# A change to a kernel

A Trainium2 kernel in raw Bass. Each change is traced through the code before it is run; then its result is given, and at the end why.

## The inputs

From the reference program:

~~~python
D_MODEL = 2048
BATCH = 1
SEQ = 256
DEPTH = 1
HEAD_DIM = 128
N_MLSTM_HEADS = D_MODEL // 2 // HEAD_DIM
N_RET_HEADS = D_MODEL // 2 // HEAD_DIM
D_MLSTM = N_MLSTM_HEADS * HEAD_DIM
D_RET = N_RET_HEADS * HEAD_DIM
D_MIX = D_MLSTM + D_RET
D_PROJ = 4 * D_MLSTM + 2 * N_MLSTM_HEADS + 4 * D_RET
CHUNK = 128
CONV_WIDTH = 4
ROPE_BASE = 10000.0
D_FF = -(-(8 * D_MODEL) // (3 * 256)) * 256
NORM_EPS = 1e-6
kernel_name = "hybrid_mlstm_retention_sandwich_block"
SPLITS = list(np.cumsum([D_MLSTM, D_MLSTM, D_MLSTM, D_MLSTM, N_MLSTM_HEADS, N_MLSTM_HEADS, D_RET, D_RET, D_RET]))
_drawn_inputs = setup_inputs
def setup_inputs(seed: int = 0) -> dict:
    key = jax.random.key(seed)
    ks = jax.random.split(key, 20)
    f32 = jnp.float32
    def nrm(k, shape, scale):
        return jax.random.normal(k, shape, f32) * scale
    def gain(k, shape):
        return 1.0 + 0.02 * jax.random.normal(k, shape, f32)
    x = jax.random.normal(ks[0], (BATCH, SEQ, D_MODEL), f32)
    start = jax.random.randint(ks[1], (BATCH, 1), 0, 1024, dtype=jnp.int32)
    positions = (start + jnp.arange(SEQ, dtype=jnp.int32)[None, :]).astype(jnp.int32)
    b_fgate = jnp.linspace(3.0, 6.0, N_MLSTM_HEADS, dtype=f32)[None, :] + nrm(ks[7], (DEPTH, N_MLSTM_HEADS), 0.01)
    return {
        "x": x,
        "positions": positions,
        "g_mix_pre": gain(ks[2], (DEPTH, D_MODEL)),
        "w_in": nrm(ks[3], (DEPTH, D_MODEL, D_PROJ), D_MODEL ** -0.5),
        "conv_w": nrm(ks[4], (DEPTH, CONV_WIDTH, 2 * D_MLSTM), CONV_WIDTH ** -0.5),
        "conv_b": nrm(ks[5], (DEPTH, 2 * D_MLSTM), 0.02),
        "b_igate": nrm(ks[6], (DEPTH, N_MLSTM_HEADS), 0.1),
        "b_fgate": b_fgate,
        "g_mlstm_head": gain(ks[8], (DEPTH, D_MLSTM)),
        "g_ret_head": gain(ks[9], (DEPTH, D_RET)),
        "w_out": nrm(ks[10], (DEPTH, D_MIX, D_MODEL), D_MIX ** -0.5),
        "g_mix_post": gain(ks[11], (DEPTH, D_MODEL)),
        "g_ffn_pre": gain(ks[12], (DEPTH, D_MODEL)),
        "w_gate": nrm(ks[13], (DEPTH, D_MODEL, D_FF), D_MODEL ** -0.5),
        "w_up": nrm(ks[14], (DEPTH, D_MODEL, D_FF), D_MODEL ** -0.5),
        "w_down": nrm(ks[15], (DEPTH, D_FF, D_MODEL), D_FF ** -0.5),
        "g_ffn_post": gain(ks[16], (DEPTH, D_MODEL)),
    }
def setup_inputs(seed=0):
    import zlib
    import numpy as np
    out = dict(_drawn_inputs(seed))
    spreads = {}
    factors = {'conv_b': 2.695,
     'b_igate': 148.377,
     'g_mlstm_head': 57.431,
     'g_ret_head': 48.551,
     'g_mix_post': 3.541,
     'g_ffn_pre': 3.496,
     'g_ffn_post': 53.543}
    for name, (base, spread) in spreads.items():
        noise = np.random.default_rng([zlib.crc32(name.encode()), seed]).standard_normal(out[name].shape)
        drawn = base * np.exp(spread * noise) if base else spread * noise
        out[name] = __import__('jax').numpy.asarray(drawn.astype(out[name].dtype))
    for name, factor in factors.items():
        out[name] = (out[name] * factor).astype(out[name].dtype)
    return out
~~~

## The kernel

This version passes the check below. Parts that the changes do not touch are left out, as marked.

~~~python
import math
from contextlib import ExitStack
import numpy as np
import concourse.bass as bass
from concourse import mybir
ALU = mybir.AluOpType
ACT = mybir.ActivationFunctionType
F32 = mybir.dt.float32
F32R = mybir.dt.float32r
I32 = mybir.dt.int32
P = 128
SEQ = 256
D = 2048
HD = 128
HEADS = 8
DH = HEADS * HD
D_FF = 5632
KT = D // P
KF = D_FF // P
TT = SEQ // P
CONV = 4
EPS = 1e-6
SCALE = HD ** -0.5
COL_RET = 4 * DH + 2 * HEADS
SUB = 1024
RAW_CHUNKS = 4
AHEAD = 4
R_V = 0
R_IN = R_V + 4
R_OUT = R_IN + 12
R_FF = R_OUT + 4
PAIRS = D_FF // 256
R_DOWN = R_FF + PAIRS
DOWN_SUBS = KF // 2
N_SUBS = 8 * R_DOWN + 4 * DOWN_SUBS
SPLIT_OUT = 2
E_IN = 4
E_OUT = E_IN + 24
E_FF = E_OUT + 4
E_DOWN = E_FF + 2 * PAIRS
C_GPRE, C_GFFN, C_CONVB, C_GHEAD, C_CONVW = 0, 16, 32, 48, 64
# ... lines 42 to 44 left out
ROUND = 1.5 * 2.0 ** 23
LOG_GAMMA = [math.log(1.0 - 2.0 ** (-5.0 - h)) for h in range(HEADS)]
S_SQ, S_VAR, S_SD, S_RSTD = 0, 2, 4, 6
S_PSQ, S_PSUM, S_PVAR, S_PSD, S_PRSTD = 8, 16, 18, 20, 22
S_SPARE = 24
S_HEAD, S_HEAD_COLS = 32, 16
H_DEN, H_RECIP, H_SQ, H_VAR, H_SD, H_RSTD, H_SCALE = range(0, 14, 2)
def event_of(rnd, unit):
    return 2 * rnd - 4 + unit
def gate_round(group):
    return R_IN + 3 * group + 2
def start_tiles(s):
    return {0: range(4), 2: range(4, 8), AHEAD: range(8, KT)}.get(s, ())
def head_at(rnd, s, first):
    for group in range(4):
        n, odd = divmod(8 * (rnd - gate_round(group)) + s - first, 2)
        if not odd and 0 <= n < 4:
            return 4 * group + n
    return None
def unit_at(rnd, s, lag):
    rnd, s = rnd - (lag > s), (s - lag) % 8
    if R_IN <= rnd < R_OUT and s % 4 == 3:
        return (*divmod(rnd - R_IN, 3), s // 4)
    return None
def hybrid_layer(nc, x, positions, g_mix_pre, w_in, conv_w, conv_b, b_igate, b_fgate, g_mlstm_head,
                 g_ret_head, w_out, g_mix_post, g_ffn_pre, w_gate, w_up, w_down, g_ffn_post,
                 inv_freq, out):
    with ExitStack() as ctx:
        def sb(name, shape, dt=F32, stack=ctx):
            return stack.enter_context(nc.sbuf_tensor(name, shape, dt))
        def sem(name):
            return ctx.enter_context(nc.semaphore(name))
# ... lines 77 to 80 left out
        columns = sb("columns", [P, 2, P])
        ident, coef = columns[:, 0, :], columns[:, 1, :]
        rms_row = columns[:].rearrange("p a c -> p (a c)")
        right = sb("right", [P, 2, SEQ])
        stat = sb("stat", [P, S_HEAD + 2 * S_HEAD_COLS])
        mixer = ExitStack()
        late = ExitStack()
        mixed = sb("mixed", [P, TT, D], stack=late)
        g_post1 = sb("g_post1", [P, D], stack=late)
        late.close()
        decay = sb("decay", [P, 2 * HEADS, 3 * P], stack=mixer)
        v_sb = sb("v_sb", [P, TT, 2 * HEADS, HD + 1], stack=mixer)
        hT = sb("hT", [P, KT, 2 * SEQ], F32R, stack=mixer)
        start = ExitStack()
        h0 = sb("h0", [P, TT, D], stack=start)
        sel = sb("sel", [HEADS, HEADS, P], stack=start)
        sel_r = sb("sel_r", [HEADS, HEADS, P], F32R, stack=start)
        neg_m = sb("neg_m", [HEADS, 2, SEQ], F32R, stack=start)
        rel = sb("rel", [P, 3 * P], stack=start)
        wg = sb("wg", [P, KT, 64], stack=start)
        wg_both = sb("wg_both", [P, KT, 104], F32R, stack=start)
        start.close()
        mixT = sb("mixT", [P, KT, 2 * SEQ], F32R, stack=mixer)
        qT = sb("qT", [P, 4, SEQ], stack=mixer)
        kT = sb("kT", [P, 4, SEQ], stack=mixer)
        gT = sb("gT", [P, 4, SEQ], stack=mixer)
        probs = sb("probs", [P, 3 * P], stack=mixer)
        y = sb("y", [P, 2, TT, HD], stack=mixer)
        pre = sb("pre", [P, 2, SEQ + CONV - 1], stack=mixer)
        cosT = sb("cosT", [P, SEQ], stack=mixer)
        sinT = sb("sinT", [P, SEQ], stack=mixer)
        a_col = sb("a_col", [P, TT, HEADS], stack=mixer)
        floor = sb("floor", [P, TT, 2 * HEADS], stack=mixer)
        vec = sb("vec", [P, 4], stack=mixer)
        mixer.close()
        new = pre[:, :, CONV - 1:]
        spin = gT[:, 0:2, :]
        ffn = ExitStack()
        ffT = sb("ffT", [P, KF, 2 * SEQ], F32R, stack=ffn)
        last = ExitStack()
        ff_out = sb("ff_out", [P, TT, D], stack=last)
        g_post2 = sb("g_post2", [P, D], stack=last)
        last.close()
        h2T = sb("h2T", [P, KT, 2 * SEQ], F32R, stack=ffn)
        ff_g = sb("ff_g", [P, 2, SEQ], stack=ffn)
        ff_u = sb("ff_u", [P, 2, SEQ], stack=ffn)
        ctx.callback(ffn.close)
        def row(n):
            return h0[:, n // 8, (n % 8) * SEQ:(n % 8 + 1) * SEQ]
        R_RIGHT, R_Z, R_ABS, R_EXP, R_LN, R_A, R_F, R_M, R_NEGM, R_NEGROW, R_ONES,\
            R_LEFT_LO, R_RIGHT_LO = range(13)
        bank = ctx.enter_context(nc.psum_tensor("bank", [P, 8, 512], F32))
        B_S, B_PV, B_T = 4, 5, 7
        def acc(pair):
            return bank[:, 2 * pair:2 * pair + 2, :]
        def spread(h):
            return bank[:, 4 + h // 2, (h % 2) * SEQ:(h % 2 + 1) * SEQ]
        def pv_out(a):
            return bank[:, B_PV + a % 2, 0:TT * (HD + 1)].rearrange("p (t c) -> p t c", t=TT)
        raw_full = [sem(f"raw_full{n}") for n in range(RAW_CHUNKS)]
        hi_done = sem("hi_done")
        lo_done = sem("lo_done")
        sub_done = sem("sub_done")
        acc_free = sem("acc_free")
        right_ready = sem("right_ready")
        x_in = [sem(f"x_in{t}") for t in range(TT)]
        small_in = sem("small_in")
        wg_in = sem("wg_in")
        post_in = sem("post_in")
        zeroed = sem("zeroed")
        consts = sem("consts")
        dve_step = sem("dve_step")
        sq_done = sem("sq_done")
# ... lines 154 to 161 left out
        coef_ready = sem("coef_ready")
        wg_rounded = sem("wg_rounded")
        wg_ready = sem("wg_ready")
        gates_full = sem("gates_full")
# ... lines 166 to 179 left out
        pv_done = sem("pv_done")
        den_ready = sem("den_ready")
        recip_ready = sem("recip_ready")
        y_ready = sem("y_ready")
        tile_full = sem("tile_full")
        yT_done = sem("yT_done")
        mix_ready = sem("mix_ready")
        mix_hi = sem("mix_hi")
        mix_lo = sem("mix_lo")
        gate_normed = sem("gate_normed")
        silu_done = sem("silu_done")
        gate_scaled = sem("gate_scaled")
        rms_spread = sem("rms_spread")
        ff_ready = sem("ff_ready")
        ff_hi = sem("ff_hi")
        ff_lo = sem("ff_lo")
        stored = sem("stored")
        SMALL = 16 * 10
        CONSTS = 8
        V_HEADS = TT
        V_POST1 = V_HEADS + 2 * HEADS + 1
        V_NORM2 = V_POST1 + TT
        V_POST2 = V_NORM2 + 1
        Q_HEADS = TT
        Q_POST1 = Q_HEADS + TT * 2 * HEADS
        Q_NORM2 = Q_POST1 + 4 * TT
        Q_POST2 = Q_NORM2 + TT
        CHUNKS = 4
        OUT_PARTS = 4
        def pair_of(group, part, u):
            return 4 * group + 2 * part + u
        block = ctx.enter_context(nc.Block())
        @block.sync
        def _(sp):
            def load(rnd, q, src, wait=True):
                if wait:
                    sp.wait_ge(lo_done, 8 * (rnd - 1) + 2 * q + 2)
                k = src.shape[1]
                sp.dma_start(raw[:, q, :].rearrange("p (k c) -> p k c", k=k), src)\
                  .then_inc(raw_full[q], 16)
            def rows(w, k0, n, col, width):
                return w[k0 * P:(k0 + n) * P, bass.ds(col, width)].rearrange("(k p) c -> p k c", p=P)
            for t in range(TT):
                sp.dma_start(resid[:, t, :], x[0, t * P:(t + 1) * P, :]).then_inc(x_in[t], 16)
            for src, r0, n in ((g_mix_pre, C_GPRE, 16), (g_ffn_pre, C_GFFN, 16),
                               (conv_b, C_CONVB, 16), (g_mlstm_head, C_GHEAD, 8),
                               (g_ret_head, C_GHEAD + 8, 8)):
                sp.dma_start(right[r0:r0 + n, 0, 0:P], src[0, :].rearrange("(r c) -> r c", c=P))\
                  .then_inc(small_in, 16)
            sp.dma_start(right[C_CONVW:C_CONVW + 64, 0, 0:P],
                         conv_w[0].rearrange("j (r c) -> (j r) c", c=P)).then_inc(small_in, 16)
            sp.dma_start(vec[0:HEADS, 2:3], b_igate[0, :].rearrange("(h o) -> h o", o=1))\
              .then_inc(small_in, 16)
            sp.dma_start(vec[32:32 + HEADS, 2:3], b_fgate[0, :].rearrange("(h o) -> h o", o=1))\
              .then_inc(small_in, 16)
            sp.dma_start(vec[:, 0:1], inv_freq).then_inc(small_in, 16)
            sp.dma_start(cosT[:].bitcast(I32), positions[0:1, :].partition_broadcast(P))\
              .then_inc(small_in, 16)
            for r in range(4):
                for q in range(4):
                    col = 2 * DH + (r % 2) * 512 + (r // 2) * COL_RET
                    load(r, q, rows(w_in, 4 * q, 4, col, 512), wait=r > 0)
            with sp.Fori(0, 2) as kind:
                with sp.Fori(0, 2) as half:
                    for n, part in enumerate((0, 1, 3)):
                        for q in range(4):
                            col = COL_RET * kind + 512 * half + (part * DH + (q // 2) * 256)
                            load(6 * kind + 3 * half + (R_IN + n), q,
                                 rows(w_in, 8 * (q % 2), 8, col, 256))
            with sp.Fori(0, 4) as g:
                for q in range(4):
                    load(g + R_OUT, q, rows(w_out, 4 * q, 4, 512 * g, 512))
            with sp.Fori(0, PAIRS) as i:
                for q in range(4):
                    load(i + R_FF, q, rows(w_gate if q < 2 else w_up, 8 * (q % 2), 8, 256 * i, 256))
            for n in range(4 * KF // 4):
                g, k = divmod(n, KF // 4)
                load(R_DOWN + n // 4, n % 4, rows(w_down, 4 * k, 4, 512 * g, 512))
            for t in range(TT):
                for c in range(OUT_PARTS):
                    sp.wait_ge(resid_ready, TT * CHUNKS + OUT_PARTS * t + c + 1)
                    cols = slice(c * D // OUT_PARTS, (c + 1) * D // OUT_PARTS)
                    sp.dma_start(out[0, t * P:(t + 1) * P, cols], resid[:, t, cols]).then_inc(stored, 16)
            sp.wait_ge(stored, 16 * TT * OUT_PARTS)
        @block.gpsimd
        def _(pool):
            pool.memset(ident, 0.0).then_inc(zeroed, 1)
            pool.memset(wg[:], 0.0).then_inc(zeroed, 1)
            pool.memset(sel[:], 0.0).then_inc(zeroed, 1)
            pool.iota(rel[:, 0:2 * P], [[1, 2 * P]], base=0, channel_multiplier=-1,
                      allow_small_or_imprecise_dtypes=True).then_inc(zeroed, 1)
            pool.iota(rel[:, 2 * P:3 * P], [[1, P]], base=0, channel_multiplier=-1,
                      allow_small_or_imprecise_dtypes=True).then_inc(zeroed, 1)
            pool.wait_ge(zeroed, 5)
            pool.affine_select(ident, ident, [[-1, P]], ALU.not_equal, 1.0, base=0,
                               channel_multiplier=1).then_inc(consts, 1)
            pool.affine_select(sel[:], sel[:], [[-1, HEADS], [0, P]], ALU.not_equal, 1.0, base=0,
                               channel_multiplier=1).then_inc(consts, 1)
            for c in (0, 2):
                pool.affine_select(rel[:, c * P:(c + 1) * P], rel[:, c * P:(c + 1) * P], [[1, P]],
                                   ALU.is_ge, 1e9, base=0, channel_multiplier=-1).then_inc(consts, 1)
            pool.memset(pre[:, :, 0:CONV - 1], 0.0).then_inc(consts, 1)
            pool.memset(v_sb[:, :, 0:HEADS, HD:HD + 1], 1.0).then_inc(consts, 1)
            pool.memset(v_sb[:, :, HEADS:2 * HEADS, HD:HD + 1], 0.0).then_inc(consts, 1)
            pool.memset(floor[:, :, HEADS:2 * HEADS], 1.0).then_inc(consts, 1)
            pool.dma_start(wg[:, :, 0:HEADS], w_in[:, 4 * DH:4 * DH + HEADS].rearrange(
                "(k p) c -> p k c", p=P)).then_inc(wg_in, 16)
            pool.dma_start(wg[:, :, 32:32 + HEADS], w_in[:, 4 * DH + HEADS:COL_RET].rearrange(
                "(k p) c -> p k c", p=P)).then_inc(wg_in, 16)
            for h in range(HEADS):
                pool.wait_ge(decay_ready, HEADS + h + 1)
                for c in (0, 2):
                    block_ = decay[:, h, c * P:(c + 1) * P]
                    ins = pool.affine_select(block_, block_, [[1, P]], ALU.is_ge, 0.0, base=0,
                                             channel_multiplier=-1)
                ins.then_inc(masked, 1)
            pool.wait_ge(probs_ready, 2 * HEADS)
            pool.dma_start(g_post1[:], g_mix_post[0:1, :].partition_broadcast(P)).then_inc(post_in, 16)
            pool.wait_ge(sub_done, 8 * R_DOWN)
            pool.dma_start(g_post2[:], g_ffn_post[0:1, :].partition_broadcast(P)).then_inc(post_in, 16)
        @block.scalar
        def _(act):
            def square_root_table():
                act.activation(stat[:, S_SPARE + 1:S_SPARE + 2], stat[:, S_SPARE:S_SPARE + 1], ACT.Sqrt)
            def hi(rnd, s):
                rnd, s = rnd + s // 8, s % 8
                act.wait_ge(raw_full[s // 2], 16 * (rnd + 1))
                act.activation(w_hi[:, s % AHEAD, :], raw[:, s // 2, (s % 2) * SUB:(s % 2 + 1) * SUB],
                               ACT.Copy).then_inc(hi_done, 1)
            def ahead(rnd, s):
                act.wait_ge(sub_done, 8 * rnd + s + 1)
                hi(rnd, s + AHEAD)
            def root(dst, src, count):
                act.wait_ge(var_ready, count)
                act.activation(dst, src, ACT.Sqrt).then_inc(sd_ready, 1)
            def transposed_hi(dst, gain, banks0, tiles=range(KT)):
                for k in tiles:
                    act.wait_ge(xT_done, banks0 + k // 2 + 1)
                    act.activation(dst[:, k, 0:SEQ], bank[:, k // 2, (k % 2) * SEQ:(k % 2 + 1) * SEQ],
                                   ACT.Copy, scale=coef[:, gain + k:gain + k + 1]).then_inc(xT_hi, 1)
            act.wait_ge(acc_free, 2)
            square_root_table()
            for t in range(TT):
                act.wait_ge(x_in[t], 16)
                act.activation(h0[:, t, :], resid[:, t, :], ACT.Square,
                               accum_out=stat[:, S_SQ + t:S_SQ + t + 1]).then_inc(sq_done, 1)
                root(stat[:, S_SD + t:S_SD + t + 1], stat[:, S_VAR + t:S_VAR + t + 1], t + 1)
            act.wait_ge(coef_ready, 1)
            for s in range(AHEAD):
                transposed_hi(hT, C_GPRE, 0, start_tiles(s))
                hi(0, s)
            transposed_hi(hT, C_GPRE, 0, start_tiles(AHEAD))
            def v_round(r, first=False):
                for s in range(8):
                    ahead(r, s)
                    if first and s == 0:
                        act.wait_ge(wg_in, 32)
                        act.activation(wg_both[:, :, 0:64], wg[:], ACT.Copy).then_inc(wg_rounded, 1)
                    if first and s == 7:
                        act.activation(sel_r[:], sel[:], ACT.Copy)
                    if first and s in (4, 6):
                        n = s // 2 - 2
                        act.wait_ge(angles, n + 1)
                        act.activation((sinT, cosT)[n][:], row(2 + n), ACT.Sin,
                                       scale=1.0 if n else vec[:, 1:2]).then_inc(rope_ready, 1)
                    if first and s >= 6:
                        act.wait_ge(consts, CONSTS)
                        for h in range(4 * s - 24, 4 * s - 20):
                            act.activation(decay[:, HEADS + h, :], rel[:], ACT.Exp, scale=LOG_GAMMA[h])\
                               .then_inc(decay_ready, 1)
            v_round(0, first=True)
            with act.Fori(1, 4) as r:
                v_round(r)
            def mlstm_decay(h):
                if h == 0:
                    act.wait_ge(cols_ready, 1)
                    act.activation(floor[:, :, 0:HEADS], floor[:, :, 0:HEADS], ACT.Exp)
                if h % 2 == 0:
                    act.wait_ge(spread_done, h + 2)
                act.activation(decay[:, h, 0:SEQ], spread(h), ACT.Exp, bias=a_col[:, 0, h:h + 1])
                act.activation(decay[:, h, SEQ:3 * P], spread(h)[:, P:2 * P], ACT.Exp,
                               bias=a_col[:, 1, h:h + 1]).then_inc(decay_ready, 1)
            def copy_right(pair, event):
                act.wait_ge(acc_free, event + 2)
                act.activation(right[:], acc(pair)[:, :, SEQ:2 * SEQ], ACT.Copy)\
                   .then_inc(right_ready, 1)
            def head_col(a, c):
                return S_HEAD + S_HEAD_COLS * (a % 2) + c
            def head_stat(a, c):
                return stat[:, head_col(a, c):head_col(a, c) + 2]
            def head_step(rnd, s):
                a = head_at(rnd, s, 4)
# ... lines 372 to 388 left out
                if a is not None:
                    act.wait_ge(mix_ready, a + 1)
                    act.activation(mixT[:, a, 0:SEQ], gT[:, a % 4, :], ACT.Copy).then_inc(mix_hi, 1)
            def mixer_step(rnd, s):
                ended = unit_at(rnd, s, 0)
                if ended:
                    copy_right(ended[2], event_of(rnd, ended[2]))
                ended = unit_at(rnd, s, 1)
                if ended and ended[1] == 2:
                    group, part, u = ended
                    two = slice(2 * u, 2 * u + 2)
# ... lines 400 to 402 left out
                ended = unit_at(rnd, s, 2)
                if ended and ended[1] < 2:
                    group, part, u = ended
                    act.wait_ge(tiles_done, pair_of(group, part, u) + 1)
                    act.activation((qT, kT)[part][:, 2 * u:2 * u + 2, :], new,
                                   ACT.Silu if group < 2 else ACT.Copy).then_inc(pair_ready, 1)
            def gate_rows():
                act.wait_ge(gates_full, 1)
                act.activation(row(R_RIGHT)[0:40], bank[0:40, 5, SEQ:2 * SEQ], ACT.Copy)
                act.activation(row(R_LEFT_LO)[0:40], bank[64:104, 5, 0:SEQ], ACT.Copy)
                act.activation(row(R_RIGHT_LO)[0:40], bank[64:104, 5, SEQ:2 * SEQ], ACT.Copy)\
                   .then_inc(gates_act, 1)
                act.wait_ge(gates_dve, 3)
                act.activation(row(R_EXP)[32:40], row(R_ABS)[32:40], ACT.Exp, scale=-1.0)\
                   .then_inc(gates_act, 1)
                act.wait_ge(gates_act, 2)
                act.activation(row(R_LN)[32:40], row(R_EXP)[32:40], ACT.Ln, bias=1.0)\
                   .then_inc(gates_act, 1)
            def gate_rows_rest():
                act.wait_ge(gates_dve, 9)
                act.activation(neg_m[:, 0, :], row(R_NEGM)[0:HEADS], ACT.Copy).then_inc(gates_act, 1)
            gate_rows()
            for rnd in range(R_IN, R_OUT):
# ... lines 426 to 434 left out
            def squares(pair, g, t, count):
                act.wait_ge(sq_done, count + TT * g + t)
                act.activation(bank[:, B_S, :], acc(pair)[:, t, :], ACT.Square,
                               accum_out=stat[:, S_PSQ + 4 * t + g:S_PSQ + 4 * t + g + 1])\
                   .then_inc(sq_done, 1)
            def last_squares(t, subs, results, count, roots):
                if t == 0:
                    act.wait_ge(tile_full, results)
                else:
                    act.wait_ge(sub_done, subs)
                squares(1, 3, t, count)
                root(stat[:, S_PSD + t:S_PSD + t + 1], stat[:, S_PVAR + t:S_PVAR + t + 1], roots + t)
# ... lines 447 to 462 left out
            for c in range(CHUNKS):
                transposed_hi(h2T, C_GFFN, KT // 2, range(4 * c, 4 * c + 4))
            def ffn_pair(i, first=False):
                for s in range(8):
                    ahead(i + R_FF, s)
# ... lines 468 to 487 left out
            for g in range(4):
                full, end = divmod(DOWN_SUBS * (g + 1) - 1, 8)
                with act.Fori(3 * g, full) as r:
                    for s in range(8):
                        ahead(r + R_DOWN, s)
# ... lines 493 to 500 left out
        def _(dve):
            steps = [0]
            def link(ins):
                steps[0] += 1
                ins.then_inc(dve_step, 1)
                dve.wait_ge(dve_step, steps[0])
            def lo(rnd, s):
                rnd, s = rnd + s // 8, s % 8
                dve.wait_ge(hi_done, 8 * rnd + s + 1)
                dve.tensor_tensor(w_lo[:, s % AHEAD, :], raw[:, s // 2, (s % 2) * SUB:(s % 2 + 1) * SUB],
                                  w_hi[:, s % AHEAD, :].bitcast(F32), ALU.subtract).then_inc(lo_done, 1)
            def transposed_lo(dst, gain, tiles0, tiles=range(KT)):
                for k in tiles:
                    dve.wait_ge(xT_hi, tiles0 + 2 * (k // 2) + 2)
                    dve.scalar_tensor_tensor(
                        dst[:, k, SEQ:2 * SEQ], bank[:, k // 2, (k % 2) * SEQ:(k % 2 + 1) * SEQ],
                        coef[:, gain + k:gain + k + 1], dst[:, k, 0:SEQ].bitcast(F32),
                        ALU.mult, ALU.subtract).then_inc(xT_lo, 1)
            dve.memset(vec[0:64, 1:2], 1.0)
            dve.memset(vec[64:128, 1:2], -1.0)
# ... lines 521 to 537 left out
            for s in range(AHEAD):
                transposed_lo(hT, C_GPRE, 0, start_tiles(s))
                lo(0, s)
            transposed_lo(hT, C_GPRE, 0, start_tiles(AHEAD))
            pos, ang, turns = row(0), row(1), row(4)
            def angle(dst, quarter):
                link(dve.tensor_scalar(turns, ang, 1.0 / (2 * math.pi), quarter, ALU.mult, ALU.add))
                link(dve.tensor_scalar(turns, turns, ROUND, None, ALU.add))
                link(dve.tensor_scalar(turns, turns, ROUND, quarter, ALU.subtract, ALU.subtract))
                link(dve.scalar_tensor_tensor(dst, turns, -TWO_PI_1, ang, ALU.mult, ALU.add))
                link(dve.scalar_tensor_tensor(dst, turns, -TWO_PI_2, dst, ALU.mult, ALU.add))
                link(dve.scalar_tensor_tensor(dst, turns, -TWO_PI_3, dst, ALU.mult, ALU.add))
                dve.tensor_scalar(dst, dst, -3.1415925, 3.1415925, ALU.max, ALU.min).then_inc(angles, 1)
            def v_rounds(i, first=False):
                for e in range(2):
                    for s in range(8):
                        lo(2 * i + e, s + AHEAD)
                        if first and e == 0 and s == 2:
                            dve.wait_ge(small_in, SMALL)
                            link(dve.tensor_copy(pos, cosT[:].bitcast(I32)))
                            link(dve.tensor_scalar(ang, pos, vec[:, 0:1], None, ALU.mult))
                            angle(row(2), 0.0)
                        if first and e == 0 and s == 4:
                            angle(row(3), 0.25)
                        if first and e == 0 and s == 5:
                            dve.wait_ge(wg_rounded, 1)
                            dve.tensor_tensor(wg_both[:, :, 64:104], wg[:, :, 0:40],
                                              wg_both[:, :, 0:40].bitcast(F32), ALU.subtract)\
                               .then_inc(wg_ready, 1)
                    dve.wait_ge(sub_done, 16 * i + (8 * e + 8))
                    for t in range(TT):
                        ins = dve.tensor_copy(v_sb[:, t, bass.ds(8 * i + 4 * e, 4), 0:HD],
                                              acc(e)[:, t, :].rearrange("p (h c) -> p h c", c=HD))
                    ins.then_inc(acc_free, 1)
            v_rounds(0, first=True)
            v_rounds(1)
            def gates(ins, n):
                ins.then_inc(gates_dve, 1)
                dve.wait_ge(gates_dve, n)
            def rowi(n):
                return row(n)[0:HEADS]
            def rowf(n):
                return row(n)[32:32 + HEADS]
            dve.wait_ge(rope_ready, 2)
            dve.wait_ge(gates_act, 1)
            for n, p0 in enumerate((0, 32)):
# ... lines 584 to 591 left out
            dve.wait_ge(gates_act, 3)
            gates(dve.scalar_tensor_tensor(rowf(R_A), rowf(R_Z), 0.0, rowf(R_LN), ALU.min, ALU.subtract), 4)
            gates(dve.tensor_tensor_scan(rowf(R_F), rowf(R_ONES), rowf(R_A), 0.0, ALU.mult, ALU.add), 5)
            def gate_rows_rest():
                gates(dve.tensor_copy(rowi(R_F), rowf(R_F)), 6)
                gates(dve.tensor_tensor(rowi(R_A), rowi(R_Z), rowi(R_F), ALU.subtract), 7)
                gates(dve.tensor_tensor_scan(rowi(R_M), rowi(R_A), rowi(R_A), 0.0, ALU.max, ALU.max), 8)
                gates(dve.tensor_scalar(rowi(R_NEGM), rowi(R_M), -1.0, None, ALU.mult), 9)
                gates(dve.scalar_tensor_tensor(rowi(R_NEGROW), rowi(R_F), -1.0, rowi(R_M), ALU.mult,
                                               ALU.subtract), 10)
                dve.wait_ge(gates_act, 4)
                dve.tensor_tensor(neg_m[:, 1, :], rowi(R_NEGM), neg_m[:, 0, :].bitcast(F32),
                                  ALU.subtract).then_inc(gates_dve, 1)
            def gate_columns():
                dve.wait_ge(cols_T, 1)
                cols = bank[:, 4, 0:4 * HEADS].rearrange("p (n t h) -> p n t h", n=2, t=TT)
                dve.tensor_copy(a_col[:], cols[:, 0])
                dve.wait_ge(consts, CONSTS)
                dve.tensor_copy(floor[:, :, 0:HEADS], cols[:, 1]).then_inc(cols_ready, 1)
            def unit_sums(rnd, u, part):
                event = event_of(rnd, u)
                dve.wait_ge(right_ready, event - E_IN + 1)
                summed = gT[:, 2 * u:2 * u + 2, :] if part == 2 else new
                dve.tensor_tensor(summed, acc(u)[:, :, 0:SEQ], right[:], ALU.add).then_inc(acc_free, 1)
                dve.wait_ge(acc_free, event + 3)
            def signalled(ins):
                steps[0] += 1
                ins.then_inc(dve_step, 1)
                return steps[0]
            conv_step = [0, 0]
            def convolve(group, part, u, half):
# ... lines 623 to 637 left out
            def rotate(group, part, u, half):
                if half == 0:
                    for p0, p1 in ((0, 64), (64, 0)):
                        ins = dve.tensor_tensor(spin[p0:p0 + 64], new[p1:p1 + 64],
                                                two(sinT[p1:p1 + 64, :], 64), ALU.mult)
                    link(ins)
                    conv_step[0] = signalled(dve.tensor_tensor(new, new, two(cosT[:], P), ALU.mult))
                else:
                    dve.wait_ge(dve_step, conv_step[0])
                    dve.tensor_tensor(new, new, spin, ALU.add).then_inc(tiles_done, 1)
            def two(table, rows):
                return table.unsqueeze(1).to_broadcast([rows, 2, SEQ])
            def weigh(a):
                dve.wait_ge(scores_done, a + 1)
                dve.wait_ge(*((masked, a + 1) if a < HEADS else (decay_ready, HEADS)))
                if a >= 1:
                    dve.wait_ge(pv_done, a)
                dve.scalar_tensor_tensor(probs[:], bank[:, B_S, 0:3 * P], SCALE, decay[:, a, :],
                                         ALU.mult, ALU.mult).then_inc(probs_ready, 1)
            def head_stat(a, c):
                c += S_HEAD + S_HEAD_COLS * (a % 2)
                return stat[:, c:c + 2]
            def head_recip(a):
                dve.wait_ge(den_ready, a + 1)
                link(dve.tensor_tensor(head_stat(a, H_DEN), head_stat(a, H_DEN), floor[:, :, a], ALU.max))
                dve.reciprocal(head_stat(a, H_RECIP), head_stat(a, H_DEN)).then_inc(recip_ready, 1)
            def head_variance(a):
                dve.wait_ge(sq_done, Q_HEADS + TT * (a + 1))
                dve.tensor_scalar(head_stat(a, H_VAR), head_stat(a, H_SQ), 1.0 / HD, EPS, ALU.mult,
                                  ALU.add).then_inc(var_ready, 1)
            def head_scaled(a):
                dve.wait_ge(sd_ready, V_HEADS + a + 1)
                link(dve.reciprocal(head_stat(a, H_RSTD), head_stat(a, H_SD)))
                link(dve.tensor_tensor(head_stat(a, H_SCALE), head_stat(a, H_RSTD),
                                       head_stat(a, H_RECIP), ALU.mult))
                if a >= 2:
                    dve.wait_ge(yT_done, a - 1)
                for t in range(TT):
                    ins = dve.tensor_scalar(y[:, a % 2, t, :], pv_out(a)[:, t, 0:HD],
                                            head_stat(a, H_SCALE)[:, t:t + 1], None, ALU.mult)
                ins.then_inc(y_ready, 1)
            def mix(a):
                dve.wait_ge(yT_done, a + 1)
                dve.wait_ge(gate_sig, a // 2 + 1)
                dve.scalar_tensor_tensor(gT[:, a % 4, :], bank[:, B_T, 0:SEQ],
                                         coef[:, C_GHEAD + a:C_GHEAD + a + 1], gT[:, a % 4, :],
                                         ALU.mult, ALU.mult).then_inc(mix_ready, 1)
            def mix_rest(a):
                dve.wait_ge(mix_hi, a + 1)
                dve.tensor_tensor(mixT[:, a, SEQ:2 * SEQ], gT[:, a % 4, :],
                                  mixT[:, a, 0:SEQ].bitcast(F32), ALU.subtract).then_inc(mix_lo, 1)
            def head_step(rnd, s):
                for step, first in ((weigh, 0), (mix, 6), (head_scaled, 4), (head_variance, 3),
                                    (head_recip, 2), (mix_rest, 8)):
                    a = head_at(rnd, s, first)
                    if a is not None:
                        step(a)
# ... lines 695 to 718 left out
            def emptied(pair, dst, gain, g, squares0):
                for t in range(TT):
                    dve.wait_ge(sq_done, squares0 + TT * g + t + 1)
                    ins = dve.tensor_tensor(dst[:, t, 512 * g:512 * (g + 1)], acc(pair)[:, t, :],
                                            gain[:, 512 * g:512 * (g + 1)], ALU.mult)
                ins.then_inc(acc_free, 1)
            def last_columns(dst, gain, squares0, t, sd_count):
                dve.wait_ge(sq_done, squares0 + TT * 3 + t + 1)
                link(dve.tensor_reduce(stat[:, S_PSUM + t:S_PSUM + t + 1],
                                       stat[:, S_PSQ + 4 * t:S_PSQ + 4 * t + 4],
                                       mybir.AxisListType.X, ALU.add))
                dve.tensor_scalar(stat[:, S_PVAR + t:S_PVAR + t + 1], stat[:, S_PSUM + t:S_PSUM + t + 1],
                                  1.0 / D, EPS, ALU.mult, ALU.add).then_inc(var_ready, 1)
                link(dve.tensor_tensor(dst[:, t, 3 * 512:D], acc(1)[:, t, :], gain[:, 3 * 512:D],
                                       ALU.mult))
                dve.wait_ge(sd_ready, sd_count + t)
                link(dve.reciprocal(stat[:, S_PRSTD + t:S_PRSTD + t + 1],
                                    stat[:, S_PSD + t:S_PSD + t + 1]))
            def add_result(src, t, c0, c1):
                dve.scalar_tensor_tensor(resid[:, t, c0:c1], src[:, t, c0:c1],
                                         stat[:, S_PRSTD + t:S_PRSTD + t + 1], resid[:, t, c0:c1],
                                         ALU.mult, ALU.add).then_inc(resid_ready, 1)
# ... lines 741 to 765 left out
            def token_norms_a():
                dve.wait_ge(sq_done, Q_NORM2 + TT)
                dve.tensor_scalar(stat[:, S_VAR:S_VAR + 2], stat[:, S_SQ:S_SQ + 2], 1.0 / D, EPS,
                                  ALU.mult, ALU.add).then_inc(var_ready, 1)
                dve.wait_ge(sd_ready, V_NORM2)
                link(dve.reciprocal(stat[:, S_RSTD:S_RSTD + 2], stat[:, S_SD:S_SD + 2]))
                for t in range(TT):
                    link(dve.memset(ff_u[:, 0, t * P:(t + 1) * P], 1.0))
                    dve.tensor_scalar(ff_u[:, 0, t * P:(t + 1) * P], ff_u[:, 0, t * P:(t + 1) * P],
                                      stat[:, S_RSTD + t:S_RSTD + t + 1], None, ALU.mult)\
                       .then_inc(h_ready, 1)
            def token_norms_b():
                dve.wait_ge(rms_spread, 1)
                link(dve.tensor_copy(rms_row, bank[:, B_S, 0:SEQ]))
            def ffn_pair(i, first=False):
                for s in range(8):
                    lo(i + R_FF, s + AHEAD)
# ... lines 783 to 828 left out
        def _(pe):
            def mm(out_, lhsT, rhs, start, stop):
                return pe.matmul(out_, lhsT, rhs, start=start, stop=stop, skip_group_check=True)
            def transposed(src, t, b):
                for k in range(2):
                    ins = pe.transpose(bank[:, b, k * SEQ + t * P:k * SEQ + (t + 1) * P],
                                       src[:, t, (2 * b + k) * P:(2 * b + k + 1) * P], ident)
                if t == TT - 1:
                    ins.then_inc(xT_done, 1)
            def sub_columns(rnd, s, act_T, pair):
                pe.wait_ge(lo_done, 8 * rnd + s + 1)
                slot, quarter = s % AHEAD, s % 4
                for c in range(2):
                    for j in range(4):
                        k = 4 * quarter + j
                        cols = slice(256 * j + P * c, 256 * j + P * (c + 1))
                        mm(bank[:, 2 * pair + c, :], w_hi[:, slot, cols], act_T[:, k, :], k == 0, False)
                        ins = mm(bank[:, 2 * pair + c, 0:SEQ], w_lo[:, slot, cols], act_T[:, k, 0:SEQ],
                                 False, k == KT - 1)
                ins.then_inc(sub_done, 1)
            def unit_columns(rnd, unit, event, act_T, before=None, after=None):
                pe.wait_ge(acc_free, event + 1)
                for q in range(4):
                    s = 4 * unit + q
                    if before:
                        before(s)
                    sub_columns(rnd, s, act_T, unit)
                    if after:
                        after(s)
            def sub_tokens(count, slot, act_T, pair, k0, last, tiles=range(TT)):
                pe.wait_ge(lo_done, count)
                for j in range(2):
                    k, w = k0 + j, slice(512 * j, 512 * (j + 1))
                    for t in tiles:
                        hi_x = act_T[:, k, t * P:(t + 1) * P]
                        lo_x = act_T[:, k, SEQ + t * P:SEQ + (t + 1) * P]
                        mm(bank[:, 2 * pair + t, :], hi_x, w_hi[:, slot, w], k == 0, False)
                        mm(bank[:, 2 * pair + t, :], hi_x, w_lo[:, slot, w], False, False)
                        ins = mm(bank[:, 2 * pair + t, :], lo_x, w_hi[:, slot, w], False, k == last)
                if TT - 1 in tiles:
                    ins.then_inc(sub_done, 1)
                return ins
            def last_subs(rnd, first, subs, act_T, pair):
                for t in range(TT):
                    for s in range(first, subs):
                        ins = sub_tokens(rnd + s + 1, (rnd + s) % AHEAD, act_T, pair, 2 * s,
                                         2 * subs - 1, (t,))
                    if t == 0:
                        ins.then_inc(tile_full, 1)
            def keep_clock(products, b):
                for _ in range(products):
                    mm(bank[:, b, 0:P], ident, ident, True, True)
            pe.wait_ge(consts, 1)
            keep_clock(17, 6)
            pe.wait_ge(small_in, SMALL)
            pe.transpose(bank[:, 7, 0:P], right[:, 0, 0:P], ident).then_inc(coef_T, 1)
            def start_transposed(t, c):
                pe.wait_ge(h_ready, CHUNKS * t + c + 1)
                for b in (2 * c, 2 * c + 1):
                    transposed(h0, t, b)
            for c in range(CHUNKS - 1):
                start_transposed(0, c)
            pe.wait_ge(coef_ready, 1)
            keep_clock(2, 7)
            for c in range(CHUNKS - 1):
                start_transposed(1, c)
            keep_clock(6, 7)
            for t in range(TT):
                start_transposed(t, CHUNKS - 1)
            with pe.Fori(0, 2) as i:
                for e in range(2):
                    pe.wait_ge(acc_free, 2 * i + (e + 1))
                    for s in range(8):
                        pe.wait_ge(xT_lo, max(2 * s + 2, 4))
                        sub_tokens(16 * i + (8 * e + s + 1), s % AHEAD, hT, e, 2 * s, KT - 1)
            pe.wait_ge(wg_ready, 1)
            for k in range(KT):
                ins = mm(bank[0:104, 5, :], wg_both[:, k, :], hT[:, k, :], k == 0, k == KT - 1)
            ins.then_inc(gates_full, 1)
            def gate_columns():
                pe.wait_ge(gates_dve, 11)
                for n, r in enumerate((R_A, R_NEGROW)):
                    for t in range(TT):
                        c = (TT * n + t) * HEADS
                        ins = pe.transpose(bank[:, 4, c:c + HEADS], row(r)[0:HEADS, t * P:(t + 1) * P],
                                           ident[0:HEADS, 0:HEADS])
                ins.then_inc(cols_T, 1)
            def spread_rows():
                pe.wait_ge(consts, CONSTS)
                pe.wait_ge(cols_ready, 1)
                for h in range(HEADS):
                    mm(spread(h), sel_r[:, h, :], neg_m[:, 0, :], True, False)
                    mm(spread(h), sel_r[:, h, :], neg_m[:, 1, :], False, True).then_inc(spread_done, 1)
            def scores(group, n):
                pe.wait_ge(decay_ready, 2 * HEADS)
                pe.wait_ge(pair_ready, 4 * group + (3 + n // 2))
                mm(bank[:, B_S, 0:SEQ], kT[:, n, 0:P], qT[:, n, :], True, True)
                mm(bank[:, B_S, SEQ:SEQ + P], kT[:, n, P:2 * P], qT[:, n, P:2 * P], True, True)\
                    .then_inc(scores_done, 1)
            def weighted(group, n):
                pe.wait_ge(probs_ready, 4 * group + (n + 1))
                pe.wait_ge(y_ready, 4 * group + (n + 1))
                o = bank[:, B_PV + n % 2, :]
                v = v_sb[:, :, bass.ds(4 * group + n, 1), :].rearrange("p t o c -> p t (o c)")
                mm(o[:, 0:HD + 1], probs[:, 0:P], v[:, 0, :], True, True)
                mm(o[:, HD + 1:2 * (HD + 1)], probs[:, P:2 * P], v[:, 0, :], False, False)
                mm(o[:, HD + 1:2 * (HD + 1)], probs[:, 2 * P:3 * P], v[:, 1, :], False, True)\
                    .then_inc(pv_done, 1)
            def turned(group, n):
                pe.wait_ge(y_ready, 4 * group + (n + 3))
                if n:
                    pe.wait_ge(mix_ready, 4 * group + n)
                for t in range(TT):
                    ins = pe.transpose(bank[:, B_T, t * P:(t + 1) * P], y[:, n % 2, t, :], ident)
                ins.then_inc(yT_done, 1)
            def gate_units(group, rnd, event):
                def before(s):
                    if s % 2 == 0:
                        scores(group, s // 2)
                def after(s):
                    if s % 2 == 1:
                        weighted(group, s // 2)
                        if s >= 5:
                            turned(group, (s - 5) // 2)
                for u in range(2):
                    unit_columns(rnd, u, event + u, hT, before, after)
            def left_over(group):
                return lambda s: turned(group, 2 + s // 2) if s in (1, 3) else None
            unit_columns(R_IN, 0, event_of(R_IN, 0), hT)
            unit_columns(R_IN, 1, event_of(R_IN, 1), hT,
                         after=lambda s: gate_columns() if s == 6 else None)
            for u in range(2):
                unit_columns(R_IN + 1, u, event_of(R_IN + 1, u), hT,
                             after=lambda s: spread_rows() if s == 0 else None)
            with pe.Fori(0, 3) as j:
                gate_units(j, 3 * j + gate_round(0), 6 * j + event_of(gate_round(0), 0))
                for n in (1, 2):
                    for u in range(2):
                        unit_columns(3 * j + (gate_round(0) + n), u,
                                     6 * j + event_of(gate_round(0) + n, u), hT,
                                     after=left_over(j) if n == 1 else None)
            gate_units(3, gate_round(3), event_of(gate_round(3), 0))
            for g in range(4):
                pe.wait_ge(acc_free, E_OUT + g + 1)
                for s in range(8 if g < 3 else 8 - SPLIT_OUT):
                    if g == 0:
                        pe.wait_ge(mix_lo, 2 * s + 2)
                    sub_tokens(8 * (R_OUT + g) + s + 1, s % AHEAD, mixT, g % 2, 2 * s, KT - 1)
                    if g == 0:
                        left_over(3)(s)
            last_subs(8 * (R_OUT + 3), 8 - SPLIT_OUT, 8, mixT, 1)
            def chunk_transposed(c):
                for t in range(TT):
                    pe.wait_ge(resid_ready, ((1, 3), (3, 4), (5, 6), (7, 8))[c][t])
                    for b in (2 * c, 2 * c + 1):
                        transposed(resid, t, b)
            def first_pair(s):
                if s < 4:
                    pe.wait_ge(xT_lo, KT + 4 * (s + 1))
            def first_pair_after(s):
                if s < 2:
                    chunk_transposed(s + 2)
                if s == 5:
                    pe.wait_ge(h_ready, CHUNKS * TT + TT)
                    for t in range(TT):
                        ins = mm(bank[:, B_S, t * P:(t + 1) * P], ff_u[:, 0, t * P:(t + 1) * P], ident,
                                 True, True)
                    ins.then_inc(rms_spread, 1)
# ... lines 997 to 1012 left out
_INS = ["x", "positions", "g_mix_pre", "w_in", "conv_w", "conv_b", "b_igate", "b_fgate",
        "g_mlstm_head", "g_ret_head", "w_out", "g_mix_post", "g_ffn_pre", "w_gate", "w_up", "w_down",
        "g_ffn_post"]
def kernel(**inputs):
# ... lines 1017 to 1023 left out
    for name in _INS + ["inv_freq"]:
# ... lines 1025 to 1028 left out
        args.append(nc.dram_tensor(f"in_{name}", a.shape, mybir.dt.from_np(a.dtype),
                                   kind="ExternalInput").ap())
    out = nc.dram_tensor("out_0", (1, SEQ, D), F32, kind="ExternalOutput").ap()
# ... lines 1032 to 1035 left out
~~~

## The check

Each version is built for the chip and then run in the instruction-level simulator with its race detector on. The run must end, and the outputs must be finite and agree with the reference within bounds. A version can fail by a data race, a semaphore race, a deadlock, NaN or inf, wrong values, a read of memory that it has not written, or a refusal by the build. The simulator fills memory that was never written with NaN and refuses most reads of bytes that still belong to an earlier tile.

## Change 1, to the kernel above

~~~diff
--- before.py
+++ after.py
@@ -97,8 +97,8 @@
         sel_r = sb("sel_r", [HEADS, HEADS, P], F32R, stack=start)
         neg_m = sb("neg_m", [HEADS, 2, SEQ], F32R, stack=start)
         rel = sb("rel", [P, 3 * P], stack=start)
-        wg = sb("wg", [P, KT, 64], stack=start)
-        wg_both = sb("wg_both", [P, KT, 104], F32R, stack=start)
+        wg = sb("wg", [P, KT, 2 * HEADS], stack=start)
+        wg_both = sb("wg_both", [P, KT, P], F32R, stack=start)
         start.close()
         mixT = sb("mixT", [P, KT, 2 * SEQ], F32R, stack=mixer)
         qT = sb("qT", [P, 4, SEQ], stack=mixer)
@@ -127,6 +127,8 @@
         ctx.callback(ffn.close)
         def row(n):
             return h0[:, n // 8, (n % 8) * SEQ:(n % 8 + 1) * SEQ]
+        def gate_halves(c0):
+            return wg_both[:, :, c0:c0 + 64].rearrange("p k (a c) -> p k a c", c=32)[:, :, :, 0:HEADS]
         R_RIGHT, R_Z, R_ABS, R_EXP, R_LN, R_A, R_F, R_M, R_NEGM, R_NEGROW, R_ONES,\
             R_LEFT_LO, R_RIGHT_LO = range(13)
         bank = ctx.enter_context(nc.psum_tensor("bank", [P, 8, 512], F32))
@@ -195,7 +197,7 @@
         ff_lo = sem("ff_lo")
         stored = sem("stored")
         SMALL = 16 * 10
-        CONSTS = 8
+        CONSTS = 9
         V_HEADS = TT
         V_POST1 = V_HEADS + 2 * HEADS + 1
         V_NORM2 = V_POST1 + TT
@@ -239,6 +241,8 @@
                 for q in range(4):
                     col = 2 * DH + (r % 2) * 512 + (r // 2) * COL_RET
                     load(r, q, rows(w_in, 4 * q, 4, col, 512), wait=r > 0)
+                if r == 1:
+                    sp.dma_start(wg[:], rows(w_in, 0, KT, 4 * DH, 2 * HEADS)).then_inc(wg_in, 16)
             with sp.Fori(0, 2) as kind:
                 with sp.Fori(0, 2) as half:
                     for n, part in enumerate((0, 1, 3)):
@@ -264,13 +268,13 @@
         @block.gpsimd
         def _(pool):
             pool.memset(ident, 0.0).then_inc(zeroed, 1)
-            pool.memset(wg[:], 0.0).then_inc(zeroed, 1)
+            pool.memset(wg_both[:].bitcast(F32), 0.0).then_inc(consts, 1)
             pool.memset(sel[:], 0.0).then_inc(zeroed, 1)
             pool.iota(rel[:, 0:2 * P], [[1, 2 * P]], base=0, channel_multiplier=-1,
                       allow_small_or_imprecise_dtypes=True).then_inc(zeroed, 1)
             pool.iota(rel[:, 2 * P:3 * P], [[1, P]], base=0, channel_multiplier=-1,
                       allow_small_or_imprecise_dtypes=True).then_inc(zeroed, 1)
-            pool.wait_ge(zeroed, 5)
+            pool.wait_ge(zeroed, 4)
             pool.affine_select(ident, ident, [[-1, P]], ALU.not_equal, 1.0, base=0,
                                channel_multiplier=1).then_inc(consts, 1)
             pool.affine_select(sel[:], sel[:], [[-1, HEADS], [0, P]], ALU.not_equal, 1.0, base=0,
@@ -282,10 +286,6 @@
             pool.memset(v_sb[:, :, 0:HEADS, HD:HD + 1], 1.0).then_inc(consts, 1)
             pool.memset(v_sb[:, :, HEADS:2 * HEADS, HD:HD + 1], 0.0).then_inc(consts, 1)
             pool.memset(floor[:, :, HEADS:2 * HEADS], 1.0).then_inc(consts, 1)
-            pool.dma_start(wg[:, :, 0:HEADS], w_in[:, 4 * DH:4 * DH + HEADS].rearrange(
-                "(k p) c -> p k c", p=P)).then_inc(wg_in, 16)
-            pool.dma_start(wg[:, :, 32:32 + HEADS], w_in[:, 4 * DH + HEADS:COL_RET].rearrange(
-                "(k p) c -> p k c", p=P)).then_inc(wg_in, 16)
             for h in range(HEADS):
                 pool.wait_ge(decay_ready, HEADS + h + 1)
                 for c in (0, 2):
@@ -332,9 +332,6 @@
             def v_round(r, first=False):
                 for s in range(8):
                     ahead(r, s)
-                    if first and s == 0:
-                        act.wait_ge(wg_in, 32)
-                        act.activation(wg_both[:, :, 0:64], wg[:], ACT.Copy).then_inc(wg_rounded, 1)
                     if first and s == 7:
                         act.activation(sel_r[:], sel[:], ACT.Copy)
                     if first and s in (4, 6):
@@ -348,8 +345,13 @@
                             act.activation(decay[:, HEADS + h, :], rel[:], ACT.Exp, scale=LOG_GAMMA[h])\
                                .then_inc(decay_ready, 1)
             v_round(0, first=True)
-            with act.Fori(1, 4) as r:
-                v_round(r)
+            v_round(1)
+            v_round(2)
+            act.wait_ge(wg_in, 16)
+            act.wait_ge(consts, CONSTS)
+            act.activation(gate_halves(0), wg[:].rearrange("p k (a c) -> p k a c", a=2), ACT.Copy)\
+               .then_inc(wg_rounded, 1)
+            v_round(3)
             def mlstm_decay(h):
                 if h == 0:
                     act.wait_ge(cols_ready, 1)
@@ -559,10 +561,10 @@
                             angle(row(2), 0.0)
                         if first and e == 0 and s == 4:
                             angle(row(3), 0.25)
-                        if first and e == 0 and s == 5:
+                        if i == 1 and e == 1 and s == 1:
                             dve.wait_ge(wg_rounded, 1)
-                            dve.tensor_tensor(wg_both[:, :, 64:104], wg[:, :, 0:40],
-                                              wg_both[:, :, 0:40].bitcast(F32), ALU.subtract)\
+                            dve.tensor_tensor(gate_halves(64), wg[:].rearrange("p k (a c) -> p k a c", a=2),
+                                              gate_halves(0).bitcast(F32), ALU.subtract)\
                                .then_inc(wg_ready, 1)
                     dve.wait_ge(sub_done, 16 * i + (8 * e + 8))
                     for t in range(TT):
@@ -903,7 +905,7 @@
                         sub_tokens(16 * i + (8 * e + s + 1), s % AHEAD, hT, e, 2 * s, KT - 1)
             pe.wait_ge(wg_ready, 1)
             for k in range(KT):
-                ins = mm(bank[0:104, 5, :], wg_both[:, k, :], hT[:, k, :], k == 0, k == KT - 1)
+                ins = mm(bank[0:104, 5, :], wg_both[:, k, 0:104], hT[:, k, :], k == 0, k == KT - 1)
             ins.then_inc(gates_full, 1)
             def gate_columns():
                 pe.wait_ge(gates_dve, 11)
~~~

### Trace

1. The hunks, in order.
- `wg` shrinks from [P, 16, 64] to [P, 16, 16]. `wg_both` grows from [P, 16, 104] to [P, 16, 128] F32R.
- New view `gate_halves(c0)`: columns c0..c0+7 and c0+32..c0+39 of `wg_both`.
- `CONSTS` goes from 8 to 9.
- SP: one load of `wg` after the r == 1 loads, `wg_in` +16.
- Pool: the memset of `wg` (`zeroed`) becomes a memset of `wg_both` through an F32 view, incrementing `consts`. The wait on `zeroed` goes from 5 to 4. Two pool DMAs are dropped.
- ACT: the rounding copy moves from round 0, s == 0, to between rounds 2 and 3. The `Fori` becomes three direct calls.
- DVE: the low-part subtraction moves to i == 1, e == 1, s == 1.
- PE: the gate product names columns 0:104.

2. Sizes and overlaps. Per partition, `wg` goes from 4096 to 1024 bytes and `wg_both` from 6656 to 8192, a net drop of 1536. From the start of the `start` stack, h0, sel, sel_r, neg_m and rel take 16384 + 4096 + 4096 + 2048 + 1536 = 28160. So `wg` is 28160–29184 and `wg_both` 29184–37376. After `start.close()`, `mixT` covers 0–32768, `qT` 32768–36864 and `kT` 36864–40960, so the last two overlay `wg_both`. Could an early write of `qT` hit it? ACT runs `act.wait_ge(gates_full, 1)` in `gate_rows()` before the R_IN rounds, and `gates_full` comes from the last gate matmul. That line closes the overlay for ACT's writes of qT and kT; `mixT` follows later still.

3. `gate_halves`. c0 = 0 takes 0:64 as (a=2, c=32) and keeps 0..7 and 32..39. c0 = 64 takes 64:128, inside the 128 columns, and keeps 64..71 and 96..103. `wg` as (a=2, c=8) has shape [P, 16, 2, 8], equal to both. The input gates land at columns 0..7 and the forget gates at 32..39, as the removed DMAs placed them. The product's 0:104 covers both halves, and the gaps 8..31, 40..63 and 72..95 come from the memset. Every column the product reads has a writer.

4. SP load. `rows(w_in, 0, KT, 4 * DH, 2 * HEADS)` gives [128, 16, 16], the whole of `wg`, so the dropped memset leaves no unwritten byte. It is one DMA with one +16 on `wg_in`, and ACT now waits for 16 instead of 32. The Trainium skill (DMA: Bandwidth & Descriptors) states that the full 16 means all data has landed. That closes this read.

5. `consts` total. The new increments are wg_both 1, ident 1, sel 1, rel 2, pre 1, v_sb 2, floor 1, which is 9. `CONSTS = 9` is therefore reached and means all of them. `zeroed` now counts ident, sel and two iotas, which is 4, matching the new wait.

6. ACT timing. `v_round(2)` ends with `ahead(2, 7)`, which is hi(3, 3). Then come the waits on `wg_in` 16 and `consts` 9, the copy, and `v_round(3)`. Could this hang? SP issues the `wg` load after r = 1, q = 3, whose wait is `lo_done` >= 8, met early. Pool reaches 9 with no wait but `zeroed`. The copy overwrites zeros from the memset, and `consts` 9 orders it. The three calls wait on the same `raw_full` and `sub_done` values as the loop. No cycle.

7. DVE timing. At i = 1, e = 1, s = 1 it has just run lo(3, 5), needing `hi_done` 30, which ACT issues in `v_round(3)` after the copy. `wg_rounded` >= 1 is then met. `wg` was ordered by ACT's wait on `wg_in` before `wg_rounded`. PE's `pe.wait_ge(wg_ready, 1)` follows its value rounds, and the subtraction does not wait on the gate product. Closed. Columns 64.. were zeroed by Pool; ACT's `consts` wait passes through `wg_rounded`.

8. Is the F32 view on the memset legal? The bytes are zeros, the same in either type, and the destination is SBUF, which GpSimd may write. Whether the builder objects to an F32 write feeding an F32R product is something the Trainium skill does not say. No verdict rests on it.

9. Low values of `consts` are the remaining question: who waits below 9? PE opens with `pe.wait_ge(consts, 1)` followed by `keep_clock(17, 6)`, which is `mm(bank[:, b, 0:P], ident, ident, True, True)`. Before the change the first increment was the ident `affine_select`, so 1 meant that ident was finished. Now Pool issues, in order: memset ident (`zeroed`), memset wg_both (`consts` +1), memset sel, two iotas, `pool.wait_ge(zeroed, 4)`, then `affine_select(ident, ident, ...)` with `consts` +1. The value 1 is reached by the memset of wg_both.

10. Does another line hold PE until the select is done? Before the first product PE has only that wait. The next wait, `small_in`, comes after the 17 products and counts SP DMAs. So PE reads `ident` from the completion of the wg_both memset onwards, while Pool still has the sel memset, the iotas and the in-place select of `ident` to do. No wait in Pool depends on PE here: `zeroed` is incremented by Pool alone. PE's reads and the select's write of the same 512 bytes per partition are unordered both ways.

11. Does timing or an unused result excuse it? Bank 6 from these products is scratch, so the numbers may survive. The later `pe.transpose(bank[:, 7, 0:P], right[:, 0, 0:P], ident)` also has no wait reaching `consts` 2, only `small_in`. A race detector judges ordering, and the Trainium skill (Trainium Architecture) says that engines synchronize only through semaphores. Even the ident memset is covered only through Pool's queue order; its own increment goes to `zeroed`, which PE never reads.

12. Is it instead a semaphore race? All `consts` increments come from the Pool queue, in one sequence, so value 1 has one source, only the wrong one. The conflict is over the memory of `ident`.

13. Weighing. Sizes, views, the moved load, copy and subtraction, and the counts of 9 and 4 all close. The one open fault is the unchanged `pe.wait_ge(consts, 1)`, now satisfied before the identity is built. It lies at the very start and holds on every schedule. The forecast is a data race on `ident` between PE's first products and Pool's `affine_select`; a builder refusal over the F32 memset is the lesser possibility.

Verdict before the run: it fails with a data race (chance of passing: 4 in 100).

### Result

The version failed with a data race.

~~~text
RaceCondition: Single-core race (core 0)
WRITE(columns) without proper synchronization with prior op READ(columns) which is PE instruction #12, but this WRITE is only synchronized with PE instructions through #0.
Prior Instruction I-3342 :  PE Matmult out=[dt.float32@bank_set+3072:[[4096, 128], [1, 128]]] in=[dt.float32@columns_set:[[256, 128], [1, 128]], dt.float32@columns_set:[[256, 128], [1, 128]]] start_tensor_calc=True stop_tensor_calc=True tile_size=(128, 128) tile_position=(0, 0) 
Current Instruction I-416 :  PL TensorScalarAffineSelect out=[dt.float32@columns_set:[[256, 128], [1, 128]]] in=[R[Pool_val_1065353216_417], dt.float32@columns_set:[[256, 128], [1, 128]]] base=0 pattern=[[-1, 128]] channel_multiplier=1 compare_op=AluOpType.not_equal fill_value=nan  update:S[consts]++1
~~~

## Trying a fix

Steps 9 and 10 found it: Pool's I-416, the select writing `columns`, against PE's I-3342, instruction #12, reading it into `bank`. The first `consts` count must again be the select's; moving the `wg_both` memset last also restores every intermediate count and keeps `CONSTS = 9`.

~~~diff
--- before.py
+++ after.py
@@ -269,5 +269,4 @@
         def _(pool):
             pool.memset(ident, 0.0).then_inc(zeroed, 1)
-            pool.memset(wg_both[:].bitcast(F32), 0.0).then_inc(consts, 1)
             pool.memset(sel[:], 0.0).then_inc(zeroed, 1)
             pool.iota(rel[:, 0:2 * P], [[1, 2 * P]], base=0, channel_multiplier=-1,
@@ -287,4 +286,5 @@
             pool.memset(v_sb[:, :, HEADS:2 * HEADS, HD:HD + 1], 0.0).then_inc(consts, 1)
             pool.memset(floor[:, :, HEADS:2 * HEADS], 1.0).then_inc(consts, 1)
+            pool.memset(wg_both[:].bitcast(F32), 0.0).then_inc(consts, 1)
             for h in range(HEADS):
                 pool.wait_ge(decay_ready, HEADS + h + 1)
~~~

With the memset ninth, `consts` 1 means the identity is built, so PE's first products follow the select. The memset still precedes Pool's first `decay_ready` wait, so no cycle arises, and ACT's wait for 9 orders it before the rounding copy. The remaining risk is a fault the early stop hid, perhaps around the moved `wg` load or the F32 zeros read as F32R; the printed orderings make that unlikely. Chance of passing: 88 in 100.

The patched version passed the check.

The run confirms that the build and the simulator accept this order; it tests neither hunk alone, and the patched version was not run on a chip. It is a cure: the products again follow the finished identity, with no new wait. What it gives up is the early place of the `wg_both` memset in Pool's queue; the rest of the change stays. The try's "must" is too strong: with the memset left early, raising PE's first wait to `pe.wait_ge(consts, 2)` would also put the products after the select, but that was not run.

## Why change 1 failed

A threshold on a shared counter stands for whichever increments come first. The rule comes from the code, and both runs bear it out. Before the change the first `consts` increment belonged to the `affine_select` that builds `ident`, so the unchanged `pe.wait_ge(consts, 1)` protected PE's reads.

On a chip the lack of order is real; the Trainium skill (Trainium Architecture) calls unsynced access to the same memory a real hazard. The reported products look like scratch. The `right` transpose also reads `ident`, with only `small_in` added, so it could use an unfinished identity. Whether timing would hide that is not run.

The trace in hindsight. The forecast was right. Step 9 decided it, by asking which instruction now supplies the first `consts` increment; step 10 named the two engines and the select. The sizes in step 2 (28160, 29184–37376, net drop 1536), the counts of 9 and 4 in step 5, and the `hi_done` value 30 in step 7 recount correctly. The patched version keeps the moved load, copy and subtraction, and the F32 view of the memset in step 8, so the doubts there are settled for the build and the simulator only. The further exposure in step 11, the transpose of `right`, goes with the same repair.

To carry over. When an increment is added to a counter that several instructions share, check every wait below the total, not only the updated total: a low threshold such as `pe.wait_ge(consts, 1)` silently changes which instruction it stands for when the new increment can arrive before the ones it counted. A new increment that is ordered after the counted ones, or after the wait, leaves it as it was.
